# Two transformer blocks with latent, differential, cross attention and gated feed-forward layers

A Trainium2 kernel in Tile, and a series of changes to it. Each change is traced through the code, then its result is given.

The kernel keeps activations as 128-partition blocks of 256 tokens and streams the weights through three `raw` slots. ScalarE copies each weight unit, apart from those marked whole, into a `hi` part, and VectorE subtracts to form `lo`, so that TensorE matmuls on F32R parts come near the precision of F32. Constants and gains sit in `ct` and `vt`, which `setup` and `setup_rest` fill by DMA from the sync queue; `self.ident`, `self.low` and `self.up` are slices of `ct`. Norm statistics become rows through `spread`, which multiplies columns by the identity, and a matmul against `ones`. Tile assigns slots by tag and, two matmuls or transposes on one tile apart, makes each access wait for earlier conflicting ones, while `later`, `tick` and the filler generators place deferred work between weight units.

## The inputs

The reference program's inputs, by name, type and shape:

~~~text
x: float32 [1, 256, 1024]
p: float32 [1, 1, 256, 256]
g_ffn1: float32 [1, 1024]
w_ffn1_gate: float32 [1, 1024, 2816]
w_ffn1_up: float32 [1, 1024, 2816]
w_ffn1_down: float32 [1, 2816, 1024]
g_mix: float32 [1, 1024]
w_in: float32 [1, 1024, 1952]
g_q_lat: float32 [1, 256]
w_q_up: float32 [1, 256, 768]
g_kv_lat: float32 [1, 128]
w_kv_up: float32 [1, 128, 1024]
g_mla_q: float32 [1, 96]
g_mla_k: float32 [1, 96]
g_diff_q: float32 [1, 64]
g_diff_k: float32 [1, 64]
lambda_q1: float32 [1, 64]
lambda_k1: float32 [1, 64]
lambda_q2: float32 [1, 64]
lambda_k2: float32 [1, 64]
g_diff_sub: float32 [1, 128]
w_out: float32 [1, 1024, 1024]
g_ffn2: float32 [1, 1024]
w_ffn2_gate: float32 [1, 1024, 2816]
w_ffn2_up: float32 [1, 1024, 2816]
w_ffn2_down: float32 [1, 2816, 1024]
g_ple_in: float32 [1, 1024]
w_ple_gate: float32 [1, 1024, 1024]
b_ple_gate: float32 [1, 1024]
w_ple_proj: float32 [1, 256, 1024]
g_ple_out: float32 [1, 1024]
mem_2: float32 [1, 256, 1024]
lb_param_2: float32 [3, 512]
mem_ln_g_2: float32 [1024]
mem_ln_b_2: float32 [1024]
ab_w_in_2: float32 [1, 1024, 3072]
hg_norm_g_2: float32 [1, 512]
cv_w_2: float32 [1, 31, 1, 512]
cv_b_2: float32 [1, 512]
cv_ln_g_2: float32 [1, 512]
cv_ln_b_2: float32 [1, 512]
ab_w_out_2: float32 [1, 1024, 1024]
pool_w_2: float32 [1, 4, 256, 256]
pool_scale_2: float32 [1, 1024]
ln_mix_g_2: float32 [2, 1024]
ln_mix_b_2: float32 [2, 1024]
xa_wq_2: float32 [2, 1024, 1024]
xa_wk_2: float32 [2, 1024, 1024]
xa_wv_2: float32 [2, 1024, 1024]
xa_wo_2: float32 [2, 1024, 1024]
ln_xa_g_2: float32 [2, 1024]
ln_xa_b_2: float32 [2, 1024]
ffn_wg_2: float32 [2, 1024, 2816]
ffn_wu_2: float32 [2, 1024, 2816]
ffn_wd_2: float32 [2, 2816, 1024]
ln_ffn_g_2: float32 [2, 1024]
ln_ffn_b_2: float32 [2, 1024]
~~~

## The kernel

This version passes the check below. Parts that the changes do not touch are left out, as marked.

~~~python
import math
from collections import deque
import numpy as np
import concourse.bass as bass
import concourse.tile as tile
from concourse import mybir
F32 = mybir.dt.float32
F32R = mybir.dt.float32r
U32 = mybir.dt.uint32
AF = mybir.ActivationFunctionType
ALU = mybir.AluOpType
AX = mybir.AxisListType
P = 128
T = 256
D = 1024
NB = D // P
DFF = 2816
NF = DFF // P
RMS_EPS = 1e-6
LN_EPS = 1e-5
ALPHA = 4.0 ** 0.25
LAM_INIT = 0.2
LOOK_HI = 4
LOOK_LO = 3
RAW_BUFS = 3
W_BUFS = 6
HEAD = 4
F_TAPS = 1
D_MIX = (2, 3)
D_XA = 2
D_F2 = 1
D_P = 1
D_PP = 2
D_LB = 1
POOL_ADDS = (1, 4)
O_HEAD = 4
A_HEAD = 3
TAP_STEP = 2
D_F1 = 5
MEM_AT = 8
TAIL_D = (1, 1)
TAIL_C = 0
X_Q = (5, 1, 1)
WARM = 10
MT_AT = 5
LAG_Q = 1
LAG_N = 1
LAG_R = 1
OUT_AT = (7, 8)
G_HEAD = 2
Q_HEAD = 3
P_HEAD = 0
C_HEAD = 2
E2_ACT = 0
TAIL_R = 0
TAIL_N = 0
F_MIX = (1, 1, 0)
F_DIFF = (0, 1, 1, 1)
MLA_LAG = 0
F_MLA = (0, 1, 0, 0, 1, 0, 0, 0, 0, 0, 0, 0)
F_GATE = 2
F_HY = (1, 0, 2, 2, 2, 1, 1)
F_POOL = (2, 2, 1, 1, 1, 1, 2, 1, 1)
WHOLE_C = ()
WHOLE_Q = (1, 2, 3)
WHOLE_G = (0,)
T_BUFS = 42
S_BUFS = 33
ST_BUFS = {2: 48, 4: 12, 6: 4, 8: 12, 32: 6, 64: 2}
def blocks(a):
    return np.asarray(a).reshape(-1, P).T
def rows(a):
    v = np.asarray(a).reshape(1, -1)
    return np.broadcast_to(v, (P, v.shape[1]))
def column(*parts):
    return np.concatenate([np.asarray(v, np.float32).reshape(-1) for v in parts]).reshape(P, 1)
def vec_items():
    z32 = np.zeros(32, np.float32)
    one32 = np.ones(32, np.float32)
    items = [(n, (lambda i, n=n: blocks(i[n]))) for n in (
        "g_ffn1", "g_mix", "g_ffn2", "g_ple_in", "b_ple_gate", "g_ple_out", "g_q_lat", "g_kv_lat",
        "g_diff_sub", "hg_norm_g_2", "cv_b_2", "cv_ln_g_2", "cv_ln_b_2", "pool_scale_2",
        "mem_ln_g_2", "mem_ln_b_2", "ln_mix_g_2", "ln_mix_b_2", "ln_xa_g_2", "ln_xa_b_2",
        "ln_ffn_g_2", "ln_ffn_b_2", "lb_param_2")]
    items += [
        ("mla_q", lambda i: column(i["g_mla_q"][0][:64], one32, z32)),
        ("mla_k", lambda i: column(i["g_mla_k"][0][:64], one32, z32)),
        ("diff_q", lambda i: column(i["g_diff_q"], i["g_diff_q"])),
        ("diff_k", lambda i: column(i["g_diff_k"], i["g_diff_k"])),
        ("rope_q", lambda i: rows(i["g_mla_q"][0][64:])),
        ("rope_k", lambda i: rows(i["g_mla_k"][0][64:])),
        ("lam", lambda i: np.concatenate([rows(i["lambda_q1"]), rows(i["lambda_q2"]),
                                          rows(i["lambda_k1"]), rows(i["lambda_k2"])], axis=1)),
        ("cv_w", lambda i: np.asarray(i["cv_w_2"])[0, :, 0, :].reshape(31, 4, P)
            .transpose(2, 1, 0).reshape(P, 124)),
    ]
    return items
VEC_COLS = dict(g_ffn1=8, g_mix=8, g_ffn2=8, g_ple_in=8, b_ple_gate=8, g_ple_out=8, g_q_lat=2,
# ... lines 99 to 102 left out
VEC_AT = {}
# ... lines 104 to 107 left out
NVEC = _n
def shape_constants():
    ident = np.eye(P, dtype=np.float32)
    i = np.arange(P)
    same = (i[:, None] // 32) == (i[None, :] // 32)
    low = (same & (i[:, None] <= i[None, :])).astype(np.float32)
    up = (same & (i[:, None] > i[None, :])).astype(np.float32)
    inv = 10000.0 ** (-np.arange(0, 32, 2, dtype=np.float64) / 32)
    ang = (np.arange(T, dtype=np.float32)[:, None] * inv.astype(np.float32)[None, :])
    cos = np.cos(ang).astype(np.float32)
    sin = np.sin(ang).astype(np.float32)
    cs = np.concatenate([cos, cos, -sin, sin], axis=1).reshape(2, P, 64).transpose(1, 0, 2)
    pos = np.arange(1, 17, dtype=np.float64)
    cnt = np.concatenate([np.maximum(w / pos, 1.0) for w in (2, 4, 8, 16)]).astype(np.float32)
    const = np.concatenate([ident, low, up, cs.reshape(P, 128), np.broadcast_to(cnt, (P, 64))],
                           axis=1).astype(np.float32)
    q = np.arange(T)
    dist = np.abs(q[:, None] - q[None, :]).astype(np.float32)
    dist = dist.reshape(2, P, T).transpose(1, 0, 2).reshape(P, 2 * T)
    bias = np.stack([-(2.0 ** (-8.0 * (h + 1) / 4)) * dist for h in range(4)])
    return const, np.ascontiguousarray(bias, np.float32)
C_ID, C_LOW, C_UP, C_CS, C_CNT, NCONST = 0, 128, 256, 384, 512, 576
def act_blocks(a):
    a = np.asarray(a).reshape(T, -1)
    return np.ascontiguousarray(a.T.reshape(-1, P, T).transpose(1, 0, 2).reshape(P, -1))
class Null:
    def __getattr__(self, name):
        return self
    def __call__(self, *a, **k):
        return self
    def __getitem__(self, k):
        return self
    def __enter__(self):
        return self
    def __exit__(self, *a):
        return False
NULL = Null()
class Net:
    def __init__(self, tc=None, aps=None, order=None, dbg=None):
        self.dry = tc is None
        self.order = [] if self.dry else order
        self.packers = {}
        self.pos = 0
        self.prepped = 0
        self.rested = 0
        self.delayed = []
        self.eager = False
        self.half = {}
        self.loaded = 0
        self.ready = {}
        self.raws = {}
        self.bg = deque()
        self.dbg = dbg
        if self.dry:
            self.nc = self.tc = NULL
            self.aps = {k: NULL for k in ("xT", "pT", "memT", "vec0", "vec", "const", "bias", "wts", "out")}
            self.pe = self.ve = self.ac = self.po = NULL
        else:
            self.tc, self.nc, self.aps = tc, tc.nc, aps
            self.pe, self.ve, self.ac, self.po = (
                tc.nc.tensor, tc.nc.vector, tc.nc.scalar, tc.nc.gpsimd)
            self.chunks = chunks_of(order)
            self.chunk_of = {}
            for c, (units, _, _) in enumerate(self.chunks):
                for u in units:
                    self.chunk_of[u] = c
    def Tt(self, name, dt=F32, w=512):
        return NULL if self.dry else self.pT.tile([P, w], dt, name=name, tag="T", bufs=T_BUFS)
    def St(self, name, w=T):
        return NULL if self.dry else self.pS.tile([P, w], F32, name=name, tag="S", bufs=S_BUFS)
    def st(self, name, w):
        return NULL if self.dry else self.pst.tile([P, w], F32, name=name, tag="st%d" % w, bufs=ST_BUFS[w])
    def ps(self, name):
        return NULL if self.dry else self.pps.tile([P, 512], F32, name=name, tag="ps", bufs=8)
    def vec(self, name, c=0, n=1):
        a = VEC_AT[name] + c
        return self.vt[:, a:a + n]
    def get(self, name, u, width, whole=False):
        self.background(1)
        if self.dry:
            self.order.append((name, u, width, whole))
            return NULL, NULL
        p = self.pos
        assert self.order[p] == (name, u, width, whole), (self.order[p], name, u)
        while self.prepped < min(p + 1 + LOOK_HI, len(self.order)):
            self.prep_hi(self.prepped)
            self.prepped += 1
        while self.rested < min(p + 1 + LOOK_LO, len(self.order)):
            self.prep_lo(self.rested)
            self.rested += 1
        self.pos += 1
        self.tick()
        return self.ready.pop(p)
    def background(self, c):
        for _ in range(c):
            if self.bg:
                try:
                    next(self.bg[0])
                except StopIteration:
                    self.bg.popleft()
    def later(self, *fns):
        if self.dry or self.eager:
            for f in fns:
                f()
        else:
            self.delayed.append(list(fns))
    def tick(self):
        for fns in list(self.delayed):
            fns.pop(0)()
        self.delayed = [f for f in self.delayed if f]
    def settle(self):
        while self.delayed:
            self.tick()
    def load_unit(self, u):
        if self.dry:
            return
        c = self.chunk_of[u]
        units, at, width = self.chunks[c]
        if c not in self.raws:
            self.raws[c] = self.praw.tile([P, 2048], F32, name="raw", tag="raw", bufs=RAW_BUFS)
            self.loaded += 1
        off = sum(self.order[j][2] for j in units if j < u)
        src = self.aps["wts"][at:at + P * width].rearrange("(p c) -> p c", p=P)
        for s in self.pieces(u, self.order[u][2]):
            s = slice(off + s.start, off + s.stop)
            self.nc.sync.dma_start(out=self.raws[c][:, s], in_=src[:, s])
    def load(self, c):
        units, at, width = self.chunks[c]
        raw = self.praw.tile([P, 2048], F32, name="raw", tag="raw", bufs=RAW_BUFS)
        src = self.aps["wts"][at:at + P * width].rearrange("(p c) -> p c", p=P)
        self.nc.sync.dma_start(out=raw[:, :width], in_=src)
        self.raws[c] = raw
        self.loaded += 1
    def prep_hi(self, i):
        c = self.chunk_of[i]
        while self.loaded < min(c + RAW_BUFS, len(self.chunks)):
            self.load(self.loaded)
        units, _, _ = self.chunks[c]
        off = sum(self.order[j][2] for j in units if j < i)
        w = self.order[i][2]
        raw = self.raws[c][:, off:off + w]
        if self.order[i][3]:
            self.half[i] = (raw, None)
            return
        hi = self.pw.tile([P, 1024], F32R, name="hi", tag="hi", bufs=W_BUFS)
        for c in self.pieces(i, w):
            self.ac.copy(hi[:, c], raw[:, c])
        self.half[i] = (raw, hi)
    def prep_first(self):
        if not self.dry:
            self.prep_hi(self.prepped)
            self.prep_lo(self.prepped)
            self.prepped += 1
            self.rested += 1
    @staticmethod
    def pieces(i, w):
        return [slice(0, w)] if i else [slice(0, 512), slice(512, w)]
    def prep_lo(self, i):
        raw, hi = self.half.pop(i)
        w = self.order[i][2]
        if hi is None:
            self.ready[i] = (raw, None)
            return
        lo = self.pw.tile([P, 1024], F32R, name="lo", tag="lo", bufs=W_BUFS)
        for c in self.pieces(i, w):
            self.ve.tensor_tensor(lo[:, c], raw[:, c], hi[:, c].bitcast(F32), ALU.subtract)
        self.ready[i] = (hi, lo)
    def flush_bg(self):
        while self.bg:
            for _ in self.bg.popleft():
                self.tick()
        self.settle()
    def mm(self, out, a, b, start=True, stop=True, **k):
        self.pe.matmul(out, a, b, start=start, stop=stop, **k)
    def stream_T(self, *a, **k):
        for _ in self.gen_T(*a, **k):
            pass
    def stream_B(self, *a, **k):
        for _ in self.gen_B(*a, **k):
            pass
    def gen_T(self, name, tiles, src, x, evac, w=T, whole=(), xf=None):
# ... lines 289 to 291 left out
        seen = set()
        self.packers[name] = lambda inp, u: np.concatenate(
            [src(inp, j, k) for j, k in tiles[8 * u:8 * u + 8]], axis=1)
        acc = {}
        for t, (j, k) in enumerate(tiles):
# ... lines 297 to 312 left out
            if last:
                evac(j, o)
                del acc[j]
            if t % 8 == 7 or t + 1 == len(tiles):
                yield
    def gen_B(self, name, K, N, kper, src, x, evac, step=None):
        self.packers[name] = lambda inp, u: np.concatenate(
            [src(inp, u * kper + i) for i in range(kper)], axis=1)
        acc = [self.ps("accB"), self.ps("accB")]
        for u in range(K // kper):
            hi, lo = self.get(name, u, kper * N)
            for i in range(kper):
                k = u * kper + i
                xk = x(k) if callable(x) else x[k]
                for t in range(2):
                    o = acc[t][:, :N]
                    xh = xk[:, t * P:(t + 1) * P]
                    xl = xk[:, T + t * P:T + (t + 1) * P]
                    c = slice(i * N, (i + 1) * N)
                    self.mm(o, xh, hi[:, c], start=(k == 0), stop=False)
                    self.mm(o, xl, hi[:, c], start=False, stop=False)
# ... lines 334 to 341 left out
    def split(self, src, gain=None, name="xs"):
        xs = self.Tt(name, F32R)
        self.split_into(xs, src, gain)
        return xs
# ... lines 346 to 357 left out
    def split_later(self, src, name="xs"):
        xs = self.Tt(name, F32R)
        hi = xs[:, :T]
        self.later(lambda: self.ac.copy(hi, src),
                   lambda: self.ve.tensor_tensor(xs[:, T:], src, hi.bitcast(F32), ALU.subtract))
        return xs
    def split_into(self, xs, src, gain=None):
        hi = xs[:, :T]
        if gain is None:
            self.ac.copy(hi, src)
            self.ve.tensor_tensor(xs[:, T:], src, hi.bitcast(F32), ALU.subtract)
        else:
            self.ac.activation(hi, src, AF.Copy, scale=gain)
            self.ve.scalar_tensor_tensor(xs[:, T:], src, gain, hi.bitcast(F32), ALU.mult, ALU.subtract)
    def setup(self):
        nc, po = self.nc, self.po
        if self.dry:
            self.v0 = self.vt = self.ct = self.ident = self.low = self.up = NULL
            self.ones = self.mhalf = self.ropes = self.lam = NULL
            self.mone = NULL
            return
        c = self.pc
        self.vt = c.tile([P, NVEC], F32, name="vt")
        self.ct = c.tile([P, NCONST], F32, name="ct")
        nc.sync.dma_start(out=self.ct[:, :P], in_=self.aps["const"][:, :P])
        self.ident = self.ct[:, C_ID:C_ID + P]
        self.low = self.ct[:, C_LOW:C_LOW + P]
        self.up = self.ct[:, C_UP:C_UP + P]
        self.ones = c.tile([P, P], F32, name="ones")
        self.mhalf = c.tile([P, 8], F32, name="mhalf")
        self.mone = c.tile([P, 2], F32, name="mone")
        po.memset(self.ones, 1.0)
        po.memset(self.mhalf, -0.5)
        po.memset(self.mone, -1.0)
        warm = self.ps("warm")
        for i in range(WARM):
            self.mm(warm[:, :P], self.ones, self.ones, start=(i == 0), stop=(i + 1 == WARM))
    def setup_rest(self):
        if not self.dry:
            self.nc.sync.dma_start(out=self.vt, in_=self.aps["vec"])
            self.nc.sync.dma_start(out=self.ct[:, P:], in_=self.aps["const"][:, P:])
    def stats(self, *a):
        return Stats(self, *a)
    def spread(self, cols):
        dg = self.Tt("dg")
        self.ve.tensor_tensor(
            dg[:, :T].rearrange("p (a b) -> p a b", a=2) if not self.dry else NULL,
            self.ident.unsqueeze(1).to_broadcast([P, 2, P]),
            cols.unsqueeze(2).to_broadcast([P, 2, P]), ALU.mult)
        return dg[:, :T]
    def bcast(self, out, dg):
        self.mm(out, self.ones, dg)
    def debug(self, name, tiles, w=T):
        if self.dbg is not None and not self.dry:
            self.dbg(self, name, tiles, w)
class Stats:
    def __init__(self, net, n, eps, sums, tail=1):
        self.net, self.n, self.eps, self.sums, self.tail = net, n, eps, sums, tail
        self.acc = [None, None]
        self.last = [[], []]
        self.k = 0
        self.z = {}
    def add(self, z):
        self.accumulate(z, self.square(z))
    def square(self, z):
        sq = self.net.St("sq")
        self.net.ac.activation(sq, z, AF.Square)
        return sq
# ... lines 426 to 483 left out
    def norm_spread(self, r):
        net = self.net
        a = net.spread(r[:, 0:2])
        net.ve.tensor_tensor(r[:, 2:4], r[:, 2:4], r[:, 0:2], ALU.mult)
        return a, net.spread(r[:, 2:4])
    def norm_rows(self, dgs):
        net = self.net
        pb = net.ps("pb")
        net.bcast(pb[:, :T], dgs[0])
        net.bcast(pb[:, T:], dgs[1])
        return pb
class Rows:
    def __init__(self, net, stats, scales=None, delay=1):
        self.net, self.stats, self.scales = net, stats, scales
        self.ready, self.pending = False, []
        net.later(*[lambda: None] * delay, self.columns, self.spread, self.rows)
    def columns(self):
        self.r = self.stats.rms() if self.scales else self.stats.norm_cols()
    def spread(self):
        self.r = self.net.spread(self.r) if self.scales else self.stats.norm_spread(self.r)
# ... lines 504 to 517 left out
    def when(self, f):
        if self.ready:
            f()
        else:
            self.pending.append(f)
    def after(self, f):
        return lambda *a: self.when(lambda: f(*a))
class Norm:
    W = T + 2
    def __init__(self, net, name, off=0, delay=1, over=1.0):
        self.delay = delay
        self.net, self.g, self.b, self.off = net, name + "_g_2", name + "_b_2", off
        self.stats = Stats(net, NB, LN_EPS / over ** 2, True, TAIL_N)
        self.pend = None
        self.xs, self.keep = {}, {}
    def add(self, k, z):
        n, ve, ac, po = self.net, self.net.ve, self.net.ac, self.net.po
        W = self.W
        g, b = n.vec(self.g, self.off + k), n.vec(self.b, self.off + k)
        xs = self.xs[k] = n.Tt("xs", F32R, 2 * W)
        for i, v in enumerate((g, b)):
# ... lines 539 to 543 left out
        def rest():
            ve.scalar_tensor_tensor(xs[:, W:W + T], z, g, xs[:, :T].bitcast(F32), ALU.mult, ALU.subtract)
            self.stats.accumulate(z, sq)
# ... lines 547 to 552 left out
    def apply(self, o, name, copy):
        n, ve = self.net, self.net.ve
        R, NM = self.rows.rb
# ... lines 556 to 561 left out
    def values(self, pace=1):
        n, ve, ac = self.net, self.net.ve, self.net.ac
        for k in range(NB):
            while not self.rows.ready:
                yield
            R, NM = self.rows.rb
# ... lines 568 to 570 left out
            ve.tensor_tensor(x, x, NM, ALU.add)
            g, b = n.vec(self.g, self.off + k), n.vec(self.b, self.off + k)
            n.later(lambda x=x, g=g, b=b: ac.activation(x, x, AF.Identity, scale=g, bias=b))
            self.keep[k] = x
            for _ in range(pace):
                yield
def w2(inp, name, l=0):
    return inp[name][l]
def cut(w, k, j):
    return w[k * P:(k + 1) * P, j * P:(j + 1) * P]
def row_tiles(nj, K, head=0, korder=None):
    ko = list(korder or range(K))
    t = [(j, k) for k in ko for j in range(head)]
    return t + [(j, k) for j in range(head, nj) for k in ko]
def glu_tiles(nj, K, head):
    return row_tiles(2 * nj, K, head)
def once(f):
    done = []
    def run():
        if not done:
            done.append(True)
            f()
    return run
def first_block(n, filler):
    ac, ve, po, pe = n.ac, n.ve, n.po, n.pe
    aps = n.aps
    n.nc.scalar.preload_act_table_set("silu_and_others")
    n.v0 = NULL if n.dry else n.pc.tile([P, NB], F32, name="v0")
    n.nc.sync.dma_start(out=n.v0, in_=aps["vec0"])
    H = []
    for k in range(0, NB, 2):
        two = n.Tt("x")
        n.nc.sync.dma_start(out=two, in_=aps["xT"][:, k * T:(k + 2) * T])
        H += [two[:, :T], two[:, T:]]
        n.load_unit(k // 2)
    n.load_unit(4)
    n.setup()
    n.load_unit(5)
    pend = []
    def enter(k, h, stat, gain):
        xs = n.Tt("xs", F32R)
        hi = xs[:, :T]
        g = n.vec(gain, k)
        ac.activation(hi, h, AF.Copy, scale=g)
        sq = stat.square(h)
        def rest():
            ve.scalar_tensor_tensor(xs[:, T:], h, g, hi.bitcast(F32), ALU.mult, ALU.subtract)
            stat.accumulate(h, sq)
        pend.append(rest)
        while len(pend) > (1 if k < NB - 1 else 0):
            pend.pop(0)()
        return xs
    def ffn(tag, H, xs, stat, wg, wu, wd, after, between=None):
        names = (wg, wu)
        tiles = glu_tiles(NF, NB, HEAD if tag == "f1" else G_HEAD)
        hd = {}
        held = {}
        rows = Rows(n, stat, (1.0, 0.5), D_F1 if tag == "f1" else D_F2)
        def evac(j, o):
            rb = rows.rb[0]
            if j % 2 == 0:
                s = n.St("s")
# ... lines 633 to 646 left out
        def evac2(j, o):
            h = n.St("h")
            ve.tensor_tensor(h, o, rows.rb[1], ALU.mult)
            ve.tensor_tensor(h, h, H[j], ALU.add)
            H[j] = h
            after(j, h)
# ... lines 653 to 655 left out
    for k in range(NB):
        g = n.v0[:, k:k + 1]
        x = xs[k] = n.Tt("xs", F32R)
        if k % 2:
# ... lines 660 to 666 left out
    def squares(a, b):
        for k in range(a, b):
            sq[k] = stat.square(H[k])
    def sums(a, b):
        for k in range(a, b):
            stat.accumulate(H[k], sq[k])
# ... lines 673 to 676 left out
    def after1(k, h):
        xm[k] = enter(k, h, stat2, "g_mix")
    px = {}
    def ple_input():
        for _ in range(30):
            yield
        for k in range(2):
            pt = n.St("pt")
            n.nc.gpsimd.dma_start(out=pt, in_=aps["pT"][:, k * T:(k + 1) * T])
            yield
            px[k] = n.split(pt, name="px")
            yield
# ... lines 689 to 695 left out
    def evac_out(j, o):
        h = n.St("h")
        ve.tensor_tensor(h, H[j], o, ALU.add)
        H[j] = h
        x3[j] = enter(j, h, stat3, "g_ffn2")
    def out(yo):
        return n.gen_T("wout", row_tiles(NB, NB, O_HEAD, [4, 5, 6, 7, 0, 1, 2, 3]),
                       lambda inp, j, k: cut(w2(inp, "w_out"), k, j), yo, evac_out)
# ... lines 704 to 711 left out
    def after2(k, h):
        x4[k] = enter(k, h, stat4, "g_ple_in")
    pstat = n.stats(NB, RMS_EPS, False, TAIL_R)
    pp = {}
    def evac_p(j, o):
        pp[j] = n.St("pp")
        ac.copy(pp[j], o)
        pstat.add(pp[j])
    def ple_norm(prow):
        while not prow.ready:
            yield
        for j in range(NB):
            ve.scalar_tensor_tensor(pp[j], pp[j], n.vec("g_ple_out", j), prow.rb[0], ALU.mult, ALU.mult)
            yield
    def ple_proj():
        n.stream_T("pproj", row_tiles(NB, 2), lambda inp, j, k: cut(w2(inp, "w_ple_proj"), k, j), px, evac_p)
        n.bg.append(ple_norm(Rows(n, pstat, (1.0,), D_PP)))
# ... lines 729 to 733 left out
    def evac_g(j, o):
        s = n.St("gate")
        ve.tensor_tensor(s, o, row4.rb[0], ALU.mult)
        ac.activation(s, s, AF.Sigmoid, bias=n.vec("b_ple_gate", j))
        H[j] = h = n.St("h")
        x5[j] = xs = n.Tt("xs", F32R)
        def add():
            ve.tensor_tensor(h, s, HP[j], ALU.add)
            ac.copy(xs[:, :T], h)
        n.later(lambda: ve.tensor_tensor(s, s, pp[j], ALU.mult), add,
                lambda: ve.tensor_tensor(xs[:, T:], h, xs[:, :T].bitcast(F32), ALU.subtract))
    HP = list(H)
# ... lines 746 to 752 left out
def three(n, ap, a):
    return NULL if n.dry else ap.rearrange("p (a b) -> p a b", a=a)
def over(n, ap, b):
    return NULL if n.dry else ap.unsqueeze(2).to_broadcast([P, ap.shape[1], b])
def inv_rms(n, ss, count):
    w = ss.shape[1] if not n.dry else 0
    n.ve.tensor_scalar(ss, ss, 1.0 / count, RMS_EPS, ALU.mult, ALU.add)
    n.po.tensor_tensor(ss, ss, n.mhalf[:, :w], ALU.pow)
def softmax_parts(n, S, bias=None, scale=1.0, sums=None):
    ve, ac = n.ve, n.ac
    mx = n.st("mx", 2)
    src = S
    if bias is None:
        ve.tensor_reduce(mx, three(n, S, 2), AX.X, ALU.max, negate=True)
        if scale != 1.0:
            ve.tensor_scalar(mx, mx, scale, None, ALU.mult)
    else:
        src = n.Tt("sb")
        for t in range(2):
            c = slice(t * T, (t + 1) * T)
            ve.tensor_tensor_reduce(src[:, c], S[:, c], bias[:, c], 1.0, -3.0e38, ALU.add, ALU.max,
                                    mx[:, t:t + 1])
        ve.tensor_scalar(mx, mx, -1.0, None, ALU.mult)
    E = n.Tt("E")
    sm = n.st("sm", 2) if sums is None else None
    for t in range(2):
        c = slice(t * T, (t + 1) * T)
        ac.activation(E[:, c], src[:, c], AF.Exp, bias=mx[:, t:t + 1], scale=scale,
                      accum_out=sm[:, t:t + 1] if sums is None else sums[t])
    return E, sm
def inverse(n, sm):
    rc = n.st("rc", 2)
    n.ve.reciprocal(rc, sm)
    return rc
def transposed(n, E, name="pt"):
    o = n.ps(name)
    for kb in range(2):
        for t in range(2):
            n.pe.transpose(o[:, kb * T + t * P:kb * T + (t + 1) * P],
                           E[:, t * T + kb * P:t * T + (kb + 1) * P], n.ident)
    return o
def mixer(n, xm, stat, filler, out):
# ... lines 795 to 797 left out
    for nm in ("rope_q", "rope_k"):
        tab = n.St("rope")
        g = n.vec(nm, 0, 32)
        cs = three(n, n.ct[:, C_CS:C_CS + 128], 2)
        tb = three(n, tab[:, :128], 2)
        if not n.dry:
            po.tensor_tensor(tb[:, :, 0:32], cs[:, :, 0:32], g.unsqueeze(1).to_broadcast([P, 2, 32]), ALU.mult)
            po.tensor_tensor(tb[:, :, 32:48], cs[:, :, 32:48], g[:, 16:32].unsqueeze(1).to_broadcast([P, 2, 16]), ALU.mult)
# ... lines 806 to 808 left out
    prod = n.St("lamp")
    lam = n.vec("lam", 0, 256)
    po.tensor_tensor(prod[:, :128], lam[:, 0:128], lam[:, 128:256], ALU.mult)
    ve.tensor_reduce(small[:, 0:2], three(n, prod[:, :128], 2), AX.X, ALU.add)
    ac.activation(small[:, 0:2], small[:, 0:2], AF.Exp)
    ve.scalar_tensor_tensor(small[:, 2:3], small[:, 0:1], LAM_INIT, small[:, 1:2], ALU.add, ALU.subtract)
    po.tensor_scalar(small[:, 3:4], n.vec("mla_q"), 96.0 ** -0.5, None, ALU.mult)
    po.tensor_scalar(small[:, 4:5], n.vec("diff_q"), 0.125, None, ALU.mult)
    po.tensor_scalar(small[:, 5:6], n.vec("g_diff_sub"), 1.0 - LAM_INIT, None, ALU.mult)
    bias = []
    for h in range(4):
        b = n.Tt("bias")
        n.nc.gpsimd.dma_start(out=b, in_=n.aps["bias"][h])
        bias.append(b)
    rm = []
    def rmix():
        return NULL if n.dry else rm[0]
    n.later(lambda: None, lambda: rm.append(stat.rms()))
    lat = {}
# ... lines 828 to 843 left out
    def scale0():
        r = rmix()
        cf = n.st("cf", 6)
        ve.tensor_tensor(three(n, cf, 3), three(n, ss0, 3),
                         NULL if n.dry else r.unsqueeze(1).to_broadcast([P, 3, 2]), ALU.mult)
        for t in range(2):
            o = lat[t]
# ... lines 851 to 873 left out
            def rest():
                ve.tensor_scalar(ss, ss, r[:, t:t + 1], None, ALU.mult)
                q = n.Tt("qn")
                ve.tensor_tensor(three(n, q, 8), three(n, o, 8), over(n, ss, 64), ALU.mult)
                dst[t] = q
# ... lines 879 to 883 left out
    def latents():
        for k in range(3):
            o = n.ps("latT")
            for t in range(2):
                pe.transpose(o[:, t * P:(t + 1) * P], lat[t][:, k * P:(k + 1) * P], n.ident)
            lx[k] = n.split(o[:, :T], n.vec("g_q_lat", k) if k < 2 else n.vec("g_kv_lat"), name="lx")
    n.stream_B("kd", NB, 512, 2, win(928, 1440), xm, qk(kd),
               step=lambda u: latents() if u == 0 else None)
    Q = {(t, g): n.Tt("Qn") for t in range(2) for g in range(2)}
    K = {(t, g): n.Tt("Kn") for t in range(2) for g in range(2)}
    V = {}
    def heads(tl):
        return NULL if n.dry else tl[:, :384].rearrange("p (h d) -> p h d", h=4)
    def nope(dst):
        def evac(t, o):
# ... lines 899 to 903 left out
            def rest():
                for g in range(2):
                    ve.tensor_tensor(heads(dst[t, g])[:, :, 0:64],
                                     three(n, o[:, g * 256:(g + 1) * 256], 4),
                                     over(n, ss[:, 4 * g:4 * g + 4], 64), ALU.mult)
            n.later(*[lambda: None] * LAG_N, rest)
        return evac
    def rope(t, o):
        sq = n.St("sqr")
        ac.activation(sq, o, AF.Square)
        ss = n.st("ss", 8)
        ve.tensor_reduce(ss, three(n, sq, 8), AX.X, ALU.add)
        inv_rms(n, ss, 32)
        n.later(*[lambda: None] * LAG_R, lambda: rope2(t, o, ss))
# ... lines 918 to 934 left out
    def evac_v(dst, scaled):
        def evac(t, o):
            v = n.Tt("v")
            if scaled:
                ac.activation(v, o, AF.Copy, scale=rmix()[:, t:t + 1])
            else:
                ac.copy(v, o)
            dst[t] = v
        return evac
    def up(name, heads_, size, a, b):
        return lambda inp, k: np.ascontiguousarray(
            w2(inp, name)[k * P:(k + 1) * P].reshape(P, heads_, size)[:, :, a:b]).reshape(P, -1)
# ... lines 947 to 976 left out
    def diff_s(h):
        parts = []
        for m in range(2):
            S = n.ps("S")
# ... lines 981 to 1006 left out
    def diff_o(h):
        s = state.pop(("P", h))
        for t in range(2):
            for kb in range(2):
                n.mm(oD[t][:, h * P:(h + 1) * P], s[:, kb * T + t * P:kb * T + (t + 1) * P],
                     vd[kb][:, h * P:(h + 1) * P], start=(kb == 0), stop=(kb == 1))
    dD = {}
    def diff_norm():
        for t in range(2):
            sq = n.Tt("sq")
            ac.activation(sq, oD[t], AF.Square)
            ss = dD[t] = n.st("ss", 4)
            ve.tensor_reduce(ss, three(n, sq, 4), AX.X, ALU.add)
            inv_rms(n, ss, 128)
    def diff_norm2():
        for t in range(2):
            ss = dD[t]
            u = n.Tt("dn")
            ve.tensor_tensor(three(n, u, 4), three(n, oD[t], 4), over(n, ss, 128), ALU.mult)
            dD[t] = u
    def diff_out(h):
        o = n.ps("oT")
        for t in range(2):
            pe.transpose(o[:, t * P:(t + 1) * P], dD[t][:, h * P:(h + 1) * P], n.ident)
        yo[4 + h] = n.split(o[:, :T], small[:, 5:6], name="yo")
# ... lines 1032 to 1048 left out
    def mla_s(h):
        S = n.ps("S")
# ... lines 1051 to 1076 left out
    def mla_out(g):
        for b in (2 * g, 2 * g + 1):
            o = n.ps("oT")
            for t in range(2):
                pe.transpose(o[:, t * P:(t + 1) * P], mD[t][:, b * P:(b + 1) * P], n.ident)
            yo[b] = n.split(o[:, :T], name="yo")
# ... lines 1083 to 1138 left out
class Lazy:
    def __init__(self, n, st, g, b, off=0, keep=None):
        self.n, self.st, self.g, self.b, self.off = n, st, g, b, off
        self.xs, self.keep, self.pb = {}, {}, None
        if keep:
            self.keep.update(keep)
    def __call__(self, k):
        while k not in self.xs:
            self.make(len(self.xs))
        return self.xs[k]
    def start(self, between=None):
        if self.pb is None:
            r = self.st.norm_cols()
            if between is not None:
                between()
            self.pb = self.st.norm_rows(self.st.norm_spread(r))
# ... lines 1155 to 1168 left out
def mem_kv(n, l, mx):
    KT, V = {}, {}
# ... lines 1171 to 1208 left out
    def __init__(self, *gens):
        self.gens = list(gens)
        self.at = 0
# ... lines 1212 to 1219 left out
    def fill(self, c):
        for _ in range(c):
            self.step()
    def through(self, i):
        while self.at <= i and self.step():
            pass
def lower_bound(n):
# ... lines 1227 to 1238 left out
    LB, OML = n.Tt("LB"), n.Tt("OML")
    dg = n.Tt("dgl")
    def spread():
        ve.tensor_tensor(three(n, dg, 4), NULL if n.dry else n.ident.unsqueeze(1).to_broadcast([P, 4, P]),
                         over(n, lt[:, 24:28], P), ALU.mult)
    def bounds():
        pl = n.ps("lb")
        n.mm(pl, n.ones, dg)
        ac.copy(LB, pl)
        ac.activation(OML, pl, AF.Identity, scale=-1.0, bias=n.ones[:, 0:1])
    return LB, OML, lambda: n.later(*[lambda: None] * D_LB, spread, lambda: None, bounds)
def hybrid(n, H, xs, filler, lb):
    ac, ve, po, pe = n.ac, n.ve, n.po, n.pe
    LB, OML, _ = lb
# ... lines 1253 to 1304 left out
    def evac_i(t, o):
        iv[t] = n.Tt("iv")
        ac.copy(iv[t], o)
# ... lines 1308 to 1339 left out
    def evac_q(j, o):
        qt[j] = n.St("qt")
        ve.tensor_tensor(qt[j], eb[j // 2][:, (j % 2) * T:(j % 2 + 1) * T], o, ALU.mult)
# ... lines 1343 to 1362 left out
    def scores(t):
# ... lines 1364 to 1369 left out
        po.memset(s, 0.0)
        if not n.dry:
            ve.copy_predicated(three(n, s, 4), n.low.bitcast(U32).unsqueeze(1).to_broadcast([P, 4, P]),
                               three(n, o, 4))
    O = {}
    def outs(t):
        o = O[t] = n.ps("O")
        for h in range(4):
            q = slice(h * P, (h + 1) * P)
            n.mm(o[:, q], sc[t][:, q], iv[t][:, q], start=(h == 0), stop=False, skip_group_check=True)
    def inter(c):
        t, r = c // 4, slice(32 * (c % 4), 32 * (c % 4) + 32)
        for h in range(4):
            q = slice(h * P, (h + 1) * P)
            n.mm(O[t][r, q], qt[h][:, 32 * c:32 * c + 32], Sst[c][:, q], start=False, stop=True,
                 skip_group_check=True, tile_position=(0, 32 * (c % 4)))
    def onorm(t):
        sq = n.Tt("sq")
        ss = n.st("ss", 4)
        for h in range(4):
            q = slice(h * P, (h + 1) * P)
            ac.activation(sq[:, q], O[t][:, q], AF.Square, accum_out=ss[:, h:h + 1])
        inv_rms(n, ss, 128)
        def rest():
            u = n.Tt("on")
            for h in range(4):
                q = slice(h * P, (h + 1) * P)
                ac.activation(u[:, q], O[t][:, q], AF.Copy, scale=ss[:, h:h + 1])
            O[t] = u
        n.later(rest)
    sg = {}
    def evac_g(j, o):
        s = sg[j] = n.St("sgg")
        ac.activation(s, o, AF.Silu)
# ... lines 1404 to 1430 left out
    def gated(h):
        o = n.ps("oT")
        for t in range(2):
            pe.transpose(o[:, t * P:(t + 1) * P], O[t][:, h * P:(h + 1) * P], n.ident)
        y = n.St("y")
        ve.scalar_tensor_tensor(y, o[:, :T], n.vec("hg_norm_g_2", h), sg[h], ALU.mult, ALU.mult)
        return y
    yo = n.split_all(gated, range(4), "yo")
    pb = cst.norm_rows(dgs)
    filler.fill(F_HY[6])
    def normed(k):
        c = k - 4
        t = n.St("nt")
        ve.tensor_tensor(t, cst.z[c], pb[:, :T], ALU.mult)
        ve.tensor_tensor(t, t, pb[:, T:], ALU.add)
        ac.activation(t, t, AF.Silu, scale=n.vec("cv_ln_g_2", c), bias=n.vec("cv_ln_b_2", c))
        return t
    def late():
        yo.update(n.split_all(normed, range(4, 8), "yo"))
    return yo, late
def cross(n, l, ln, KT, V, evac_o):
    ac, ve, po, pe = n.ac, n.ve, n.po, n.pe
    qT = {}
    def evac_q(j, o):
        t, c = ln.apply(o, "qT", ve.tensor_copy)
        n.later(lambda: ac.activation(t, t, AF.Identity, bias=c))
        qT[j] = t
    gq = n.gen_T("xq%d" % l, row_tiles(NB, NB, Q_HEAD), lambda inp, j, k: cut(w2(inp, "xa_wq_2", l), k, j),
                 ln.xs, ln.rows.after(evac_q), Norm.W)
    st, yo = {}, {}
    def sc(h):
        S = n.ps("S")
        for t in range(2):
            for b in range(2):
                n.mm(S[:, t * T:(t + 1) * T], qT[2 * h + b][:, t * P:(t + 1) * P], KT[2 * h + b],
                     start=(b == 0), stop=(b == 1))
        st["E", h] = softmax_parts(n, S, scale=1.0 / 16)
    def pd(h):
        E, sm = st["E", h]
        r = n.st("rc", 2)
        po.tensor_tensor(r, sm, n.mone, ALU.pow)
        for t in range(2):
            c = slice(t * T, (t + 1) * T)
            ac.activation(E[:, c], E[:, c], AF.Copy, scale=r[:, t:t + 1])
    def pt(h):
        o = transposed(n, st.pop(("E", h))[0])
        s = st["P", h] = n.Tt("PT")
        ac.copy(s, o)
# ... lines 1479 to 1487 left out
    def wo_src(inp, j, k):
        return cut(w2(inp, "xa_wo_2", l), k, j)
# ... lines 1490 to 1520 left out
def second_block(n, H, xs, KT, V, filler, lb):
# ... lines 1522 to 1531 left out
    X = {k: H[k] for k in range(NB)}
    for l in range(2):
# ... lines 1534 to 1539 left out
        else:
            sc = n.st("psc", 8)
            po.tensor_scalar(sc, n.vec("pool_scale_2", 0, NB), 1.0 / ALPHA, None, ALU.mult)
            pool_mixer(n, X, xs, residual(X, ln.add, sc), filler)
        filler.through(l)
        nx = Norm(n, "ln_xa", l * NB, D_XA)
        cross(n, l, ln, KT[l], V[l], residual(ln.keep, nx.add))
        X = ln.keep
# ... lines 1548 to 1550 left out
        def evac(j, o):
            t, c = ln.apply(o, "s", ac.copy)
            if j % 2 == 0:
                act = once(lambda: ac.activation(t, t, AF.Silu, bias=c))
                n.later(act)
                held[j // 2] = t, act
# ... lines 1557 to 1567 left out
        X = ln.keep
# ... lines 1569 to 1572 left out
        if l == 0:
# ... lines 1574 to 1581 left out
            X = lz.keep
        else:
# ... lines 1584 to 1590 left out
            def finish(k):
                add = po if k in POOL_ADDS else ve
                add.tensor_tensor(ts[k], ts[k], nm, ALU.add)
                x = n.St("x")
                ac.activation(x, ts[k], AF.Identity, scale=n.vec("ln_ffn_g_2", NB + k),
                              bias=n.vec("ln_ffn_b_2", NB + k))
                n.nc.sync.dma_start(out=n.aps["out"][:, k * T:(k + 1) * T], in_=x)
            for k in range(NB):
                ts[k] = n.St("nt")
# ... lines 1600 to 1604 left out
def pool_mixer(n, X, xs, evac, filler):
# ... lines 1606 to 1608 left out
    def values(pair):
        ts = {k: n.St("nt") for k in pair}
        for k in pair:
            ve.tensor_tensor(ts[k], lz.st.z[k], lz.pb[:, :T], ALU.mult)
        for k in pair:
            ve.tensor_tensor(ts[k], ts[k], lz.pb[:, T:], ALU.add)
            ac.activation(X[k], ts[k], AF.Identity, scale=n.vec(lz.g, k), bias=n.vec(lz.b, k))
    def windows(pair):
        g = pair[0] // 2
# ... lines 1618 to 1627 left out
        for k in pair:
            ve.tensor_tensor(src[k][:, 16:16 + w - 1], src[k][:, 16:16 + w - 1], n.ct[:, c:c + w - 1],
                             ALU.mult)
        for k in pair:
# ... lines 1632 to 1645 left out
def row_tiles2():
    return [(j, 2 * (j // 2) + i) for j in range(NB) for i in range(2)]
def pool_cut(inp, j, k):
    return inp["pool_w_2"][0, j // 2][(k % 2) * P:(k % 2 + 1) * P, (j % 2) * P:(j % 2 + 1) * P]
def whole(n):
# ... lines 1651 to 1656 left out
    H, xs, lb = first_block(n, filler)
    second_block(n, H, xs, KT, V, filler, lb)
def chunks_of(order):
    out, at = [], 0
    for i in range(0, len(order), 2):
        units = list(range(i, min(i + 2, len(order))))
        width = sum(order[u][2] for u in units)
        out.append((units, at, width))
        at += P * width
    return out
def plan():
    n = Net()
    whole(n)
    return n.order, n.packers
def pack_inputs(inputs, order, packers):
    inp = {k: np.asarray(v) for k, v in inputs.items()}
    parts = []
    for units, _, _ in chunks_of(order):
        parts.append(np.concatenate([packers[order[u][0]](inp, order[u][1]) for u in units], axis=1).reshape(-1))
    const, bias = shape_constants()
    vecs = {k: f(inp) for k, f in vec_items()}
    for k in VEC_COLS:
        assert vecs[k].shape == (P, VEC_COLS[k]), (k, vecs[k].shape)
    return {
        "xT": act_blocks(inp["x"]), "pT": act_blocks(inp["p"]), "memT": act_blocks(inp["mem_2"]),
        "vec0": np.ascontiguousarray(vecs["g_ffn1"], np.float32),
        "vec": np.ascontiguousarray(np.concatenate([vecs[k] for k in VEC_COLS], axis=1), np.float32),
        "const": const, "bias": bias, "wts": np.concatenate(parts),
    }
def build(tc, aps, order, dbg=None):
    net = Net(tc, aps, order, dbg)
    with tc.tile_pool(name="c", bufs=1) as pc, tc.tile_pool(name="raw", bufs=RAW_BUFS) as praw, \
            tc.tile_pool(name="w", bufs=W_BUFS) as pw, tc.tile_pool(name="T", bufs=T_BUFS) as pT, \
            tc.tile_pool(name="S", bufs=S_BUFS) as pS, tc.tile_pool(name="st", bufs=8) as pst, \
            tc.tile_pool(name="ps", bufs=8, space=bass.MemoryType.PSUM) as pps, tc.manual_schedule():
        net.pc, net.praw, net.pw, net.pT, net.pS, net.pst, net.pps = pc, praw, pw, pT, pS, pst, pps
        whole(net)
    assert net.pos == len(order)
def kernel(**inputs):
    import concourse.bacc as bacc
    from concourse.bass_utils import run_bass_kernel_spmd
    order, packers = plan()
    arrays = pack_inputs(inputs, order, packers)
    nc = bacc.Bacc("TRN2", target_bir_lowering=False, num_devices=1)
    aps = {k: nc.dram_tensor(k, v.shape, mybir.dt.from_np(v.dtype), kind="ExternalInput").ap()
           for k, v in arrays.items()}
    aps["out"] = nc.dram_tensor("out", [P, NB * T], F32, kind="ExternalOutput").ap()
    with tile.TileContext(nc) as tc:
        build(tc, aps, order)
    r = run_bass_kernel_spmd(nc, [arrays], core_ids=[0])
    y = r.results[0]["out"]
    return np.ascontiguousarray(y.reshape(P, NB, T).transpose(2, 1, 0)).reshape(1, T, D)
~~~

## The check

Each version is built for the chip and then run in the instruction-level simulator with its race detector on. The run must end, and the outputs must be finite and agree with the reference within bounds. A version can fail by a data race (a PSUM bank conflict among them), a semaphore race, a deadlock, NaN or inf, wrong values, a read of memory that it has not written, or a refusal by the build. The simulator fills memory that was never written with NaN and refuses most reads of bytes that still belong to an earlier tile. Tile gives a tile its slot at its first write; tiles of one tag take their slots in the order in which the code first writes them, while other ready work may be reordered; a deadlock over slots is found when the kernel is built.

## Change 1, to the kernel above

~~~diff
--- before.py
+++ after.py
@@ -379,7 +379,6 @@
         c = self.pc
         self.vt = c.tile([P, NVEC], F32, name="vt")
         self.ct = c.tile([P, NCONST], F32, name="ct")
-        nc.sync.dma_start(out=self.ct[:, :P], in_=self.aps["const"][:, :P])
         self.ident = self.ct[:, C_ID:C_ID + P]
         self.low = self.ct[:, C_LOW:C_LOW + P]
         self.up = self.ct[:, C_UP:C_UP + P]
~~~

The change removes from `setup` the DMA that loads the first `P` columns of `const` into `ct`. Two things are to be checked: whether every column of `ct` that `self.ident` covers is written before `spread` and the transposes read it, and whether the `ct` load in `setup_rest` precedes every reader of `self.low`, `self.up` and the `C_CS` and `C_CNT` columns.

`self.ident` is `self.ct[:, C_ID:C_ID + P]` with `C_ID` equal to 0, so it covers columns 0 to 127 of `ct`. Two DMAs filled `ct`: the removed line in `setup`, for `self.ct[:, :P]`, and the one in `setup_rest`, for `self.ct[:, P:]`, which begins at column 128. With the first gone, columns 0 to 127 have no writer, wherever `setup_rest` is called. `c.tile([P, NCONST], F32, name="ct")` writes nothing.

The readers remain. `spread` multiplies by `self.ident.unsqueeze(1).to_broadcast([P, 2, P])`, and the `Rows` object made in `ffn` queues it through `later`. `latents` and `transposed` hand `n.ident` to `pe.transpose`. No earlier write exists for such a read to wait on.

At the second place, `C_LOW`, `C_UP`, `C_CS` and `C_CNT` start at 128, 256, 384 and 512, and the `setup_rest` DMA still covers 128 to 575, so those readers keep their writer. The first instruction to use the identity reads columns of `ct` that nothing has written; on a chip it would take whatever bytes SBUF held.

Verdict: it reads memory that it has not written, or goes out of bounds.

Result: the version read memory that it had not written, or went out of bounds.

~~~text
RuntimeError: Attempt to read data for sbuf tensor ct_99 (id: 15) accessed memory that's uninitialized
~~~

## Change 2, to the kernel above

This one passes the check and is taken as given; a later change starts from it.

~~~diff
--- before.py
+++ after.py
@@ -41,7 +41,7 @@
 TAIL_D = (1, 1)
 TAIL_C = 0
 X_Q = (5, 1, 1)
-WARM = 10
+WARM = 14
 MT_AT = 5
 LAG_Q = 1
 LAG_N = 1
@@ -64,7 +64,7 @@
 WHOLE_C = ()
 WHOLE_Q = (1, 2, 3)
 WHOLE_G = (0,)
-T_BUFS = 42
+T_BUFS = 41
 S_BUFS = 33
 ST_BUFS = {2: 48, 4: 12, 6: 4, 8: 12, 32: 6, 64: 2}
 def blocks(a):
@@ -160,7 +160,7 @@
         self.dbg = dbg
         if self.dry:
             self.nc = self.tc = NULL
-            self.aps = {k: NULL for k in ("xT", "pT", "memT", "vec0", "vec", "const", "bias", "wts", "out")}
+            self.aps = {k: NULL for k in ("xT", "pT", "memT", "vec", "const", "bias", "wts", "out")}
             self.pe = self.ve = self.ac = self.po = NULL
         else:
             self.tc, self.nc, self.aps = tc, tc.nc, aps
@@ -218,7 +218,7 @@
     def settle(self):
         while self.delayed:
             self.tick()
-    def load_unit(self, u):
+    def load_unit(self, u, queue=None):
         if self.dry:
             return
         c = self.chunk_of[u]
@@ -228,9 +228,8 @@
             self.loaded += 1
         off = sum(self.order[j][2] for j in units if j < u)
         src = self.aps["wts"][at:at + P * width].rearrange("(p c) -> p c", p=P)
-        for s in self.pieces(u, self.order[u][2]):
-            s = slice(off + s.start, off + s.stop)
-            self.nc.sync.dma_start(out=self.raws[c][:, s], in_=src[:, s])
+        s = slice(off, off + self.order[u][2])
+        (queue or self.nc.sync).dma_start(out=self.raws[c][:, s], in_=src[:, s])
     def load(self, c):
         units, at, width = self.chunks[c]
         raw = self.praw.tile([P, 2048], F32, name="raw", tag="raw", bufs=RAW_BUFS)
@@ -379,7 +378,7 @@
         c = self.pc
         self.vt = c.tile([P, NVEC], F32, name="vt")
         self.ct = c.tile([P, NCONST], F32, name="ct")
-        nc.sync.dma_start(out=self.ct[:, :P], in_=self.aps["const"][:, :P])
+        nc.sync.dma_start(out=self.ct, in_=self.aps["const"])
         self.ident = self.ct[:, C_ID:C_ID + P]
         self.low = self.ct[:, C_LOW:C_LOW + P]
         self.up = self.ct[:, C_UP:C_UP + P]
@@ -395,7 +394,6 @@
     def setup_rest(self):
         if not self.dry:
             self.nc.sync.dma_start(out=self.vt, in_=self.aps["vec"])
-            self.nc.sync.dma_start(out=self.ct[:, P:], in_=self.aps["const"][:, P:])
     def stats(self, *a):
         return Stats(self, *a)
     def spread(self, cols):
@@ -594,18 +592,18 @@
 def first_block(n, filler):
     ac, ve, po, pe = n.ac, n.ve, n.po, n.pe
     aps = n.aps
+    xa, xb = ((NULL, NULL) if n.dry else
+              (n.pc.tile([P, NB + 4 * T], F32, name="xa"), n.pc.tile([P, 4 * T], F32, name="xb")))
+    n.nc.sync.dma_start(out=xa, in_=aps["xT"][:, :NB + 4 * T])
+    n.load_unit(0, n.nc.scalar)
     n.nc.scalar.preload_act_table_set("silu_and_others")
-    n.v0 = NULL if n.dry else n.pc.tile([P, NB], F32, name="v0")
-    n.nc.sync.dma_start(out=n.v0, in_=aps["vec0"])
-    H = []
-    for k in range(0, NB, 2):
-        two = n.Tt("x")
-        n.nc.sync.dma_start(out=two, in_=aps["xT"][:, k * T:(k + 2) * T])
-        H += [two[:, :T], two[:, T:]]
-        n.load_unit(k // 2)
-    n.load_unit(4)
+    n.load_unit(1)
+    n.nc.sync.dma_start(out=xb, in_=aps["xT"][:, NB + 4 * T:])
+    for u in range(2, 6):
+        n.load_unit(u)
+    n.v0 = xa[:, :NB]
+    H = [xa[:, NB + k * T:NB + (k + 1) * T] for k in range(4)] + [xb[:, k * T:(k + 1) * T] for k in range(4)]
     n.setup()
-    n.load_unit(5)
     pend = []
     def enter(k, h, stat, gain):
         xs = n.Tt("xs", F32R)
@@ -1678,8 +1676,7 @@
     for k in VEC_COLS:
         assert vecs[k].shape == (P, VEC_COLS[k]), (k, vecs[k].shape)
     return {
-        "xT": act_blocks(inp["x"]), "pT": act_blocks(inp["p"]), "memT": act_blocks(inp["mem_2"]),
-        "vec0": np.ascontiguousarray(vecs["g_ffn1"], np.float32),
+        "xT": np.concatenate([np.asarray(vecs["g_ffn1"], np.float32), act_blocks(inp["x"])], axis=1), "pT": act_blocks(inp["p"]), "memT": act_blocks(inp["mem_2"]),
         "vec": np.ascontiguousarray(np.concatenate([vecs[k] for k in VEC_COLS], axis=1), np.float32),
         "const": const, "bias": bias, "wts": np.concatenate(parts),
     }
~~~

## Change 3, to the kernel above

~~~diff
--- before.py
+++ after.py
@@ -395,7 +395,7 @@
     def setup_rest(self):
         if not self.dry:
             self.nc.sync.dma_start(out=self.vt, in_=self.aps["vec"])
-            self.nc.sync.dma_start(out=self.ct[:, P:], in_=self.aps["const"][:, P:])
+            self.nc.sync.dma_start(out=self.ct, in_=self.aps["const"])
     def stats(self, *a):
         return Stats(self, *a)
     def spread(self, cols):
~~~

The change makes `setup_rest` load all of `ct` from `const`, including the first `P` columns that `setup` also loads. Two things are to be checked: whether the second DMA into `ct` is ordered against the first and against every earlier reader of `self.ident`, and whether readers of `self.ident` on either side of that second DMA see the same identity values.

`self.ct` is created in `setup`, which also issues the DMA into `self.ct[:, :P]`, so `setup_rest` and its DMA come later in the code. The new DMA writes all 576 columns and overlaps the first one in columns 0 to 127. Both are on `nc.sync`, and the Trainium skill's page "DMA: Bandwidth & Descriptors" states that sharing a queue does not order two DMAs; a wait on the first one's completion does. Tile records both as writes of `ct`, so it puts that wait in. It also makes the second DMA wait for each earlier reader of `self.ident`, and each later reader wait for the DMA. These waits point back in code order and close no circle. `ct` keeps its one allocation, so no slot is added.

For the values, both DMAs copy `const` columns 0 to 127, where `shape_constants` puts `np.eye(P, dtype=np.float32)`. `const` is an `ExternalInput` that the kernel only reads. Readers before and after therefore see the same identity, and columns 128 to 575 are written from the same source at the same point of the code.

Verdict: it passes the check.

Result: the version passed the check.

## Change 4, on top of change 2

~~~diff
--- before.py
+++ after.py
@@ -228,8 +228,9 @@
             self.loaded += 1
         off = sum(self.order[j][2] for j in units if j < u)
         src = self.aps["wts"][at:at + P * width].rearrange("(p c) -> p c", p=P)
-        s = slice(off, off + self.order[u][2])
-        (queue or self.nc.sync).dma_start(out=self.raws[c][:, s], in_=src[:, s])
+        for s in self.pieces(u, self.order[u][2]):
+            s = slice(off + s.start, off + s.stop)
+            self.nc.sync.dma_start(out=self.raws[c][:, s], in_=src[:, s])
     def load(self, c):
         units, at, width = self.chunks[c]
         raw = self.praw.tile([P, 2048], F32, name="raw", tag="raw", bufs=RAW_BUFS)
@@ -378,7 +379,7 @@
         c = self.pc
         self.vt = c.tile([P, NVEC], F32, name="vt")
         self.ct = c.tile([P, NCONST], F32, name="ct")
-        nc.sync.dma_start(out=self.ct, in_=self.aps["const"])
+        nc.sync.dma_start(out=self.ct[:, :P], in_=self.aps["const"][:, :P])
         self.ident = self.ct[:, C_ID:C_ID + P]
         self.low = self.ct[:, C_LOW:C_LOW + P]
         self.up = self.ct[:, C_UP:C_UP + P]
~~~

The change makes `load_unit` issue each unit in the slices from `pieces`, always on `nc.sync`, and makes `setup` load only the first `P` columns of `ct`. Two things are to be checked: whether the slices `load_unit` issues cover every column of `raws` that `prep_hi` reads, and whether `ct[:, P:]` is written before `self.low`, `self.up` and the `C_CS` and `C_CNT` columns are read.

`pieces` returns `[slice(0, 512), slice(512, w)]` for unit 0 and `[slice(0, w)]` for every other unit. Shifted by `off`, the slices of a unit cover `off` to `off + w` without a gap. `prep_hi` reads exactly `self.raws[c][:, off:off + w]`. The `queue` argument is now ignored, so unit 0 also goes out on `nc.sync`; its reader still waits for the tracked write. This place holds.

`ct` has 576 columns. In the version it starts from, the load in `setup` is the only write of `ct`, because `setup_rest` there loads `vt` alone. That load now stops at column 127, and `setup_rest` is left as it was. Columns 128 to 575, 448 of them, have no writer.

`mixer` takes `n.ct[:, C_CS:C_CS + 128]`, columns 384 to 511, as `cs`, and its first `po.tensor_tensor` in the rope loop reads `cs[:, :, 0:32]`, which is columns 384 to 415 and 448 to 479. No DMA writes those columns of `ct`, so the read has no such write to wait on. `scores` with `n.low` meets the same gap. The rope tables are thus built from parts of `ct` that were never filled, on a chip from stale bytes.

Verdict: it reads memory that it has not written, or goes out of bounds.

Result: the version read memory that it had not written, or went out of bounds.

~~~text
RuntimeError: Attempt to read data for sbuf tensor ct_94 (id: 12) accessed memory that's uninitialized
~~~
